# A change to a kernel

A Trainium2 kernel in raw Bass. Each change is traced through the code before it is run; then its result is given, and at the end why.

## The inputs

From the reference program:

~~~python
D_MODEL = 1024
BATCH = 1
SEQ = 512
DEPTH = 1
CHUNK = 64
MIX_WIDTH = D_MODEL
LRU_WIDTH = MIX_WIDTH // 2
ATT_WIDTH = MIX_WIDTH - LRU_WIDTH
LRU_BLOCKS = 8
LRU_BLOCK_W = LRU_WIDTH // LRU_BLOCKS
CONV_W = 4
LRU_C = 8.0
ATT_HEADS = 8
ATT_HEAD_DIM = ATT_WIDTH // ATT_HEADS
Q_BLOCK = 128
D_FF = -(-8 * D_MODEL // (3 * 256)) * 256
IN_COLS = 2 * LRU_WIDTH + 3 * ATT_WIDTH
EPS = 1e-6
GRID_W = 64
HEAD_DIM = 64
NA_HEADS = 8
NA_KH_MAX = 8
NA_KW = 16
NA_QBLK = 16
NA_BAND = 2 * NA_KW
NA_W = NA_HEADS * HEAD_DIM
GQA_HEADS = 8
GQA_KV_HEADS = 2
GQA_QBLK = 128
ROPE_THETA = 10000.0
GQA_Q_W = GQA_HEADS * HEAD_DIM
GQA_KV_W = GQA_KV_HEADS * HEAD_DIM
MEM_TOKENS = 256
MEM_HEADS = 4
MEM_HEAD_DIM = 128
MEM_W = MEM_HEADS * MEM_HEAD_DIM
N_BRANCH = 3
BRANCH_WIDTH = 512
GATE_W = N_BRANCH * D_MODEL
IN_W = 3 * NA_W + GQA_Q_W + 2 * GQA_KV_W + MEM_W + GATE_W
N_EXPERTS = 16
EC_CAPACITY_FACTOR = 2
D_FF_EXPERT = 1024
LN_EPS = 1e-5
RMS_EPS = 1e-6
NEG_INF = -1e30
def setup_inputs(seed=0):
    out = dict(first_inputs(seed))
    for name, value in second_inputs(seed + 1).items():
        if name != "x":
            out[name + "_2"] = value
    return out
def setup_inputs(seed=0):
    import zlib
    import numpy as np
    out = dict(_drawn_inputs(seed))
    spreads = {}
    factors = {'b_rg': 8.0,
     'b_ig': 8.0,
     'b_gate_2': 8.0,
     'na_rpb_2': 28.167,
     'gqa_q_gain_2': 8.0,
     'gqa_k_gain_2': 8.0,
     'ln2_b_2': 2.751}
    for name, (base, spread) in spreads.items():
        noise = np.random.default_rng([zlib.crc32(name.encode()), seed]).standard_normal(out[name].shape)
        drawn = base * np.exp(spread * noise) if base else spread * noise
        out[name] = __import__('jax').numpy.asarray(drawn.astype(out[name].dtype))
    for name, factor in factors.items():
        out[name] = (out[name] * factor).astype(out[name].dtype)
    return out
~~~

## The kernel

This version passes the check below. Parts that the changes do not touch are left out, as marked.

~~~python
from contextlib import ExitStack
import numpy as np
import concourse.bass as bass
from concourse import mybir
P = 128
S = 512
D = 1024
KT = D // P
TT = S // P
UC = 256
DFF = 2816
E = 16
CAP = 64
DFE = 1024
M = 256
QE = 4
RS = 8
# ... lines 18 to 24 left out
AX = mybir.AxisListType.X
C_ID, C_LT, C_NEG, C_NAM, C_ONE, C_TC = 0, 128, 256, 384, 480, 608
# ... lines 27 to 29 left out
V_GMIX, V_GFFN, V_CW, V_CB, V_BRG, V_BIG, V_LAM, V_GLRU, V_GATT, V_BG, V_GQ = 0, 8, 16, 32, 36, 40, 44, 48, 52, 56, 80
V_N = 80 + 128
class Step:
    def __init__(self, kind, counts, after=None, kw=None, dst=None, src=None,
                 u=None, w=None, c0=0, K=KT, mode=None, evac=None, nt=S, row0=0, who=(), r0=0,
                 dh=None, dl=None, nf=0, T=TT, k0=0, cols=UC, scale=None, perm=False, f32=False, const=1.0, n0=0,
                 d=0, grow=None, rows=None,
                 att=None, h=0, half=0, n=0, hs=(), qt=(), nkt=(), a=None):
        self.kind, self.counts, self.after, self.kw, self.dst, self.src = kind, counts, after, kw, dst, src
        self.u, self.w, self.c0, self.K, self.mode, self.evac = u, w, c0, K, mode, evac
        self.nt, self.row0, self.who, self.r0 = nt, row0, who, r0
        self.dh, self.dl, self.nf, self.T, self.scale = dh, dl, nf, T, scale
        self.perm, self.f32, self.const, self.n0 = perm, f32, const, n0
        self.d, self.grow, self.rows = d, grow, rows
# ... lines 44 to 48 left out
    at = {}
    for st in plan:
        st.at = dict(at)
        for s, n in st.counts.items():
            at[s] = at.get(s, 0) + n
        st.end = dict(at)
    return at
def build(nc, x, w_in, w_out, w_ffn_in, w_ffn_out, mem, w_in2, w_memkv, w_branch, w_out2, w_router,
# ... lines 57 to 59 left out
    def at(name, kb, shape, dt=F32):
        return nc.alloc_sbuf_tensor_at(name, shape, dt, offset=base + int(kb * 1024), align_bytes=32)
    def sem(name):
        return ctx.enter_context(nc.semaphore(name))
# ... lines 64 to 66 left out
    X2T = at("X2T", 0, [P, KT, S])
# ... lines 68 to 92 left out
    MEMT = at("MEMT", R0 + 40, [P, 2, D])
# ... lines 94 to 100 left out
    FG = at("FG", R0 + 16, [P, 2, S])
    FP = at("FP", R0 + 20, [P, 2, S])
    VB = at("VB", R0 + 32, [P, 4, 2, 512])
    QG = at("QG", R0 + 16, [P, 4, S])
    KG = at("KG", R0 + 24, [P, 2, S])
# ... lines 106 to 112 stand in the diff
    B48 = at("B48", 160.5, [P, 8, 8, 48])
    CST = at("CST", 176.5, [P, C_N1])
    VEC = at("VEC", 180, [P, V_N])
    ST = at("ST", 181, [P, 128])
    MKT = at("MKT", 181.5, [P, 4, M])
# ... lines 118 to 125 left out
    IDB = at("IDB", 0, [P, E * CAP])
    OHT = at("OHT", 4, [P, TT, QE * CAP], F32R)
    XS = at("XS", 8, [P, KT, QE, CAP])
    SS = at("SS", 24, [P, 2, S], F32R)
    HT = at("HT", 28, [P, 2, KT, CAP])
    GUS = at("GUS", 36, [CAP, 4 * 512])
    LOH = at("LOH", 44, [CAP, 4 * 512])
    SG = at("SG", 52, [CAP, DFE])
    YHM = at("YHM", 56, [P, 2, D], F32R)
    YLM = at("YLM", 197.5, [P, 2, D], F32R)
    IOTA = at("IOTA", 205.5, [P, S])
    GCOL = at("GCOL", 180.8125, [P, E])
    ICOL = at("ICOL", 180.875, [P, E])
    LN2R = at("LN2R", 0, [P, 2, D])
    AF = at("AF", 56, [E, S])
# ... lines 141 to 147 stand in the diff
    ps = [ctx.enter_context(nc.psum_tensor(f"bank{i}", [P, 512], F32)) for i in range(8)]
    LIN, SB, TR, PV = ps[0:3], ps[3:5], ps[5:7], ps[7]
    TXB = [TR[0], TR[1], SB[0], SB[1]]
    ident = CST[:, C_ID:C_ID + P]
    ones = CST[:, C_ONE:C_ONE + P]
    def vec(c, n=1):
        return VEC[:, c:c + n]
# ... lines 155 to 161 stand in the diff
    consts_in, mem_in, rows_in, b48_in, xre_in, out_in, bd_in, bd0, moe_in = (
        sem(n) for n in "consts_in mem_in rows_in b48_in xre_in out_in bd_in bd0 moe_in".split())
    xd = nc.dram_tensor("x_saved", (S, D), F32, kind="Internal").ap().rearrange("(t p) d -> p t d", p=P)
    win_rpb = nc.dram_tensor("win_rpb", (16, 120, 48), F32, kind="Internal").ap()
# ... lines 166 to 171 stand in the diff
            e.wait_ge(s[name], v)
    plan = []
    units, results, txs = [], [], []
    narrow = []
    lin_of, prev_of = [], []
    def add(kind, counts, **kw):
        st = Step(kind, counts, **kw)
        plan.append(st)
        return st
    def unit(w, c0, K, mode, evac, dst=None, src="x", nt=S, row0=0, k0=0, split=False, **kw):
# ... lines 182 to 197 left out
        st = add("unit", counts, u=len(units), w=w, c0=c0, K=K, mode=mode, evac=evac, dst=dst, src=src,
                 nt=nt, row0=row0, who=sh, r0=len(results), k0=k0, cols=512 if mode == "wide" else UC, kw=kw)
        units.append(st)
        take_banks(st)
        st.now = (0,) if split else range(nres)
# ... lines 203 to 216 left out
    def tx(src, dh, dl, nf, T, scale=None, perm=False, f32=False, const=1.0, **kw):
        st = add("tx", dict(tx_ps=nf, tx_hi=nf, tx_lo=0 if f32 else nf), src=src, dh=dh, dl=dl, nf=nf,
                 T=T, scale=scale, perm=perm, f32=f32, const=const, n0=len(txs), kw=kw)
        txs.extend([st] * nf)
        return st
# ... lines 222 to 265 left out
    rms(X, XN, D, ready=x_in)
    tx(XN, XH, XL, KT, TT, scale=V_GMIX, feeds="x")
# ... lines 268 to 292 left out
        st = add("lnorm", dict(res=1, evA=1, yn=1), after=qkv[1], who=["act"], r0=len(results))
# ... lines 294 to 299 left out
    last = attention("stick", 4, 4, fill, lambda i: qkv[i // 8])
    rms(YT, YT, 512, after=last)
# ... lines 302 to 305 left out
    rms(X, XN, D, after=plan[-1])
    tx(XN, XH, XL, KT, TT, scale=V_GFFN, feeds="x")
# ... lines 308 to 361 left out
    tx(GQT, QG, None, 4, TT, f32=True, const=0.125, loose=True)
    tx(KVT, KG, None, 2, TT, f32=True, twice=True, loose=True)
    gq = plan[-1]
# ... lines 365 to 373 left out
        whole(branch(2, j))
    y_done = (na_last, gl, ml)
    add("msplit", dict(ms_hi=KT, ms_lo=KT), after=plan[-1])
    for k0 in (0, 4):
# ... lines 378 to 386 stand in the diff
    for st, r in results:
        a += st.who[r] == "act"
        d += st.who[r] == "dve"
        res_shares.append((a, d))
    tx_free = []
    h = l = 0
    for st in txs:
# ... lines 394 to 398 left out
    def bank_free(e, st, n):
        if prev_of[n] is not None:
# ... lines 401 to 406 left out
    class Chain:
        def __init__(self, e, name):
            self.e, self.s, self.n = e, sem(name), 0
        def link(self, ins):
            ins.then_inc(self.s, 1)
            self.n += 1
            self.e.wait_ge(self.s, self.n)
# ... lines 414 to 417 left out
        def need(self, value):
            self.e.wait_ge(self.s, value)
    def pieces(a, b):
        bank = TR[b][:, :].rearrange("p (k q) -> p k q", k=2)
# ... lines 422 to 433 left out
    def evacuated(e, n):
        a, d = res_shares[n]
        if a:
            e.wait_ge(s["evA"], a)
        if d:
            e.wait_ge(s["evD"], d)
# ... lines 440 to 485 left out
    def layer_norm_act(act, end):
        wait(act, "ms", end)
        nc.scalar.activation(ST[:, 4:8], ST[:, 97:105:2], ACT.Sqrt,
                             bias=CST[:, C_EPS5:C_EPS5 + 1]).then_inc(s["sd"], 1)
    def layer_norm_stats(link, tiles):
        V = nc.vector
# ... lines 492 to 500 stand in the diff
        ins.then_inc(s["ms"], 1)
        wait(dve, "sd", end)
# ... lines 503 to 514 stand in the diff
    ringed = [n for n in range(NX + RS) if n not in ONCE]
    (used, oht, ssr, gth, xsc, ev_lo, ev, su, hm, tp, hc, yh, yl, sct, acc) = (
        sem(n) for n in "used oht ssr gth xsc ev_lo ev su hm tp hc yh yl sct acc".split())
    GU = [LIN[0], LIN[1], LIN[2], PV]
    XG = [SB[0], SB[1], GU[2], GU[3]]
    YB = [SB, TR]
    HB = TR[0]
# ... lines 522 to 535 left out
    def experts_sp(sp):
        wait(sp, "w_lo", total)
        wait(sp, "pv", total)
        def load(p, n, first):
            i, c = divmod(n, CH)
            slot = weight_slot(n, first)
            landed = once_in[n] if place(n, first) is None else ring_in[place(n, first) % RS]
            if c < 16:
                row = (QE * p + 2 * i + c // 8) * 8 + c % 8
                src = gu_v[:, bass.ds(row, 1), :].rearrange("p a f -> p (a f)")
                sp.dma_start(slot, src).then_inc(landed, 16)
            else:
                row = (QE * p + 2 * i + (c - 16) // 4) * 4 + c % 4
                src = dn_v[:, bass.ds(row, 1), :, :].rearrange("p a k d -> p (a k) d")
                sp.dma_start(slot.rearrange("p (k d) -> p k d", k=2), src).then_inc(landed, 16)
        def body(p, first, last):
            if first:
# ... lines 553 to 559 stand in the diff
                sp.wait_ge(used, ringed[n - NX - RS] + 1 if first and n < NX + 2 * RS else 2 * CH * p + n - RS + 1)
                load(p, n, first)
        quads(sp, body)
        for t in range(TT):
            sp.wait_ge(s["nrm"], total["nrm"] + t + 1)
            sp.dma_start(out[0].rearrange("(t p) d -> t p d", p=P)[t], X[:, t, :]).then_inc(out_in, 16)
        sp.wait_ge(out_in, 16 * TT)
    def experts_pool(pool):
        pool.wait_ge(gth, 4 * QUADS)
        for i in range(2):
# ... lines 570 to 582 stand in the diff
                A(YHM[:, e, 512 * h:512 * h + 512], YB[e][h][:, :], ACT.Copy,
                  scale=GCOL[:, bass.ds(x, 1)]).then_inc(yh, 1)
        def body(p, first, last):
            for n in range(2 * CH):
                i, c = divmod(n, CH)
                C, x = 2 * CH * p + n, QE * p + 2 * i
# ... lines 589 to 591 left out
                if n == 0:
                    for b in range(4):
                        act.wait_ge(gth, 4 * p + b + 1)
                        A(XS[:, 2 * b:2 * b + 2, :, :],
                          XG[b][:, :].rearrange("p (k e c) -> p k e c", k=2, e=QE), ACT.Copy).then_inc(xsc, 1)
                if c in (8, 16):
# ... lines 598 to 600 left out
                    for b in range(4):
                        A(LOH[:, 512 * b:512 * b + 512], GU[b][CAP:P, :], ACT.Copy).then_inc(ev_lo, 1)
                if c in (9, 17):
# ... lines 604 to 606 left out
                    A(SG[:, :], GUS[:, 0:DFE], ACT.Silu).then_inc(su, 1)
                if c in (11, 19):
                    act.wait_ge(tp, x + c // 8)
                    A(HT[:, c // 8 - 1, :, :], HB[:, :].rearrange("p (f c) -> p f c", c=CAP),
                      ACT.Copy).then_inc(hc, 1)
                if c == 20:
                    act.wait_ge(used, C)
                    outputs(x, 0)
        quads(act, body)
        act.wait_ge(used, 2 * CH * QUADS)
        outputs(E - 1, 1)
# ... lines 618 to 625 stand in the diff
        dve.wait_ge(s["afp"], 1)
        link(V.tensor_reduce(ST[:, 4:8], LGT[:, :, :], AX, ALU.add))
        link(V.reciprocal(ST[:, 8:12], ST[:, 4:8]))
# ... lines 629 to 649 stand in the diff
            for h in range(2):
                dve.wait_ge(yh, 2 * x + h + 1)
                c = slice(512 * h, 512 * h + 512)
                V.scalar_tensor_tensor(YLM[:, e, c], YB[e][h][:, :], GCOL[:, bass.ds(x, 1)],
                                       YHM[:, e, c].bitcast(F32), ALU.mult, ALU.subtract).then_inc(yl, 1)
        def one_hot_tokens(p):
            for t in range(TT):
                ins = V.tensor_scalar(OHT[:, t, :], IDB[:, bass.ds(p * QE * CAP, QE * CAP)],
                                      CST[:, C_TC + t:C_TC + t + 1], None, ALU.is_equal)
            ins.then_inc(oht, 1)
        def accumulate(g, k):
            dve.wait_ge(sct, 8 * g + k + 1)
            xs = X[:, k // 2, 512 * (k % 2):512 * (k % 2) + 512]
            V.tensor_tensor(xs, TR[k % 2][:, :], xs, ALU.add).then_inc(acc, 1)
        def body(p, first, last):
            for n in range(2 * CH):
# ... lines 666 to 682 left out
                if c == 12:
                    if not (first and i == 0):
                        dve.wait_ge(sct, 8 * (2 * p + i))
                    for e in range(2):
                        ins = V.tensor_scalar(SS[:, e, :], IOTA[:, :], ICOL[:, bass.ds(QE * p + 2 * i + e, 1)],
                                              None, ALU.is_equal)
                    ins.then_inc(ssr, 1)
                if n == 14 and not last:
# ... lines 691 to 727 stand in the diff
            for d in range(KT):
                o = XG[d // 2][:, d % 2 * 256:d % 2 * 256 + 256]
                for t in range(TT):
                    T.matmul(o, X2H[:, t, d * P:d * P + P], OHT[:, t, :], start=t == 0, stop=False)
                    ins = T.matmul(o, X2L[:, t, d * P:d * P + P], OHT[:, t, :], start=False, stop=t == TT - 1)
                if d % 2:
                    ins.then_inc(gth, 1)
        def scatter(g, k, experts):
            t, c = slice(k // 2 * P, k // 2 * P + P), slice(512 * (k % 2), 512 * (k % 2) + 512)
# ... lines 737 to 746 left out
        def body(p, first, last):
            for n in range(2 * CH):
# ... lines 749 to 784 left out
                if c in (11, 18):
# ... lines 786 to 791 left out
                    T.matmul(HB[:, 0:CAP], SG[:, 0:P], ident[0:CAP, 0:CAP], start=True, stop=True)
                    for f in range(1, KT):
                        ins = T.transpose(HB[:, CAP * f:CAP * f + CAP], SG[:, f * P:f * P + P], ident[0:CAP, 0:CAP])
                    ins.then_inc(tp, 1)
            if not last:
                pe.wait_ge(yl, 2 * (QE * p + 3))
# ... lines 798 to 803 stand in the diff
    block = ctx.enter_context(nc.Block())
    xv = x[0].rearrange("(t p) d -> t p d", p=P)
    @block.sync
    def _(sp):
        for t in range(TT):
            sp.dma_start(X[:, t, :], xv[t]).then_inc(x_in[t], 16)
        landed_v = []
        for st in plan:
            if st.kind == "band":
                landed_v.append(st)
            if st.kind == "unit":
                u, K = st.u, st.K
                if u >= 2:
                    sp.wait_ge(s["w_lo"], u - 1)
                dst = RAW[:, u % 2, :K * st.cols].rearrange("p (k c) -> p k c", c=st.cols)
                if st.evac == "ffn":
                    for g in range(2):
                        src = st.w[:, g * DFF + st.c0:g * DFF + st.c0 + P].rearrange("(k p) c -> p k c", p=P)
                        sp.dma_start(dst[:, :, g * P:g * P + P], src).then_inc(raw_in[u % 2], 16)
                else:
                    src = st.w[st.row0:st.row0 + K * P, st.c0:st.c0 + st.cols].rearrange("(k p) c -> p k c", p=P)
                    for h in range(2):
                        kk = slice(h * K // 2, (h + 1) * K // 2)
                        sp.dma_start(dst[:, kk, :], src[:, kk, :]).then_inc(raw_in[u % 2], 16)
                while landed_v:
                    v = landed_v.pop()
                    wait(sp, "evA", v.at)
                    wait(sp, "evD", v.at)
                    cols = slice(256 * v.half, 256 * v.half + 256)
                    for cb, bs in enumerate((0, 8, 24, 32)):
                        for b in range(2):
                            for a in range(2):
                                sp.dma_start(VB[(2 * b + a) * 32:(2 * b + a) * 32 + 32, cb, :, cols],
                                             VN[a * 64 + bs:a * 64 + bs + 32, b::2, cols]).then_inc(s["band"], 16)
                if u == 1:
                    sp.dma_start(MEMT[:, :, :], mem[0].rearrange("(t p) d -> p t d", p=P)).then_inc(mem_in, 16)
            elif st is router:
                experts_sp(sp)
    @block.gpsimd
    def _(pool):
        pool_chain = Chain(pool, "pool_chain")
        pool.memset(BD[:, :, :, :], 0.0).then_inc(bd0, 1)
        pool.wait_ge(bd0, 1)
        for w, wd in enumerate((w_rg, w_ig)):
            for q in range(2):
                pool.dma_start(BD[q * 64:q * 64 + 64, w, :, q * 64:q * 64 + 64],
# ... lines 850 to 855 stand in the diff
                pool.dma_start(GFIN[:, :], rows[0].partition_broadcast(P)).then_inc(rows_in, 16)
            elif st.kind == "save":
                wait(pool, "nrm", st.at)
                pool.dma_start(xd, X[:, :, :]).then_inc(s["saved"], 16)
            elif st.kind == "reload":
                wait(pool, "res", st.at)
                pool.dma_start(X[:, :, :], xd).then_inc(xre_in, 16)
            elif st.kind == "rope":
                t = st.half
                pool.wait_ge(s["rxn"], t + 1)
# ... lines 866 to 880 stand in the diff
                                            ALU.mult).then_inc(s["xal"], 1)
                experts_pool(pool)
            elif st is txx:
                wait(pool, "saved", st.at)
                wait(pool, "tx_lo", st.end)
# ... lines 886 to 889 left out
            elif st.kind == "N":
                a, c = st.a, 24 + 2 * (st.a.n % 2)
                pool.wait_ge(s["rcp"], st.end["rcp"])
                for j in range(2):
                    pb = PB[:, a.n % 2, j, :a.nkt[j] * P]
                    ins = nc.gpsimd.tensor_scalar(pb, pb, ST[:, c + j:c + j + 1], 1.0, ALU.mult, ALU.mult)
                ins.then_inc(s["pn"], 1)
    @block.scalar
    def _(act):
        chain = Chain(act, "act_chain")
        link = chain.link
        A = nc.scalar.activation
        act.dma_start(CST[:, :], consts[:, 0:C_N1]).then_inc(consts_in, 16)
# ... lines 903 to 905 left out
        def split_hi(u):
# ... lines 907 to 910 left out
            if u >= 2:
                act.wait_ge(s["res"], units[u - 1].r0)
            A(WH[:, u % 2, :n], RAW[:, u % 2, :n], ACT.Copy).then_inc(s["w_hi"], 1)
        def evacuate(st, now):
# ... lines 915 to 917 left out
            if st.evac == "gate":
                wait(act, "band", now.at)
            for r in now.now:
                n, who = st.r0 + r, st.who[r]
                bank = LIN[lin_of[n]]
                if st.evac == "ffn" and r == 1:
                    act.wait_ge(s["evD"], res_shares[n][1])
                    f = st.kw["f"]
                    A(AH[:, f, :], FP[:, f % 2, :], ACT.Copy).then_inc(s["act_hi"], 1)
                if who != "act":
                    continue
                act.wait_ge(s["res"], n + 1)
                if st.evac == "ffn":
                    ins = A(FG[:, st.kw["f"] % 2, :], bank[:, :], ACT.Silu)
                elif st.evac == "gate":
                    wait(act, "evD", now.at)
                    ins = A(GT[:, r, :], bank[:, :], ACT.Tanh, scale=0.5,
                            bias=vec(V_BG + 8 * st.kw["g"] + 2 * st.kw["j"] + r))
# ... lines 936 to 942 left out
                ins.then_inc(s["evA"], 1)
        def pre_scores(a):
# ... lines 945 to 947 left out
            for j in range(2):
# ... lines 949 to 953 left out
                A(SE[:, n % 2, j, :nk], score_bank(a, j)[:, :nk], ACT.Sigmoid).then_inc(s["e_ab"], 1)
        def exponentials(a):
            n = a.n
            if n >= 2:
                act.wait_ge(s["tr"], n - 1)
                wait(act, "rcp", a.at, 1)
            for j in range(2):
# ... lines 961 to 964 left out
                A(PB[:, n % 2, j, :nk], src, ACT.Exp, bias=ST[:, 16 + c:17 + c],
                  accum_out=ST[:, 20 + c:21 + c]).then_inc(s["p"], 1)
        for st in plan:
# ... lines 968 to 973 left out
            elif k == "tx":
                for f in range(st.nf):
# ... lines 976 to 979 left out
                    scale = st.const if st.scale is None else vec(st.scale + f)
                    A(dst, src, ACT.Copy, scale=scale).then_inc(s["tx_hi"], 1)
            elif k == "rms":
                for t in range(TT):
# ... lines 984 to 987 left out
                    else:
                        wait(act, "evD", st.at, TT - 1 - t)
# ... lines 990 to 996 left out
                A(ST[:, 4:8], ST[:, 0:4], ACT.Sqrt, scale=1.0 / st.d, bias=eps6).then_inc(s["sd"], 1)
# ... lines 998 to 1001 left out
            elif k == "lgate":
                for c in range(4):
                    for w, dst in enumerate((LR, LI)):
                        act.wait_ge(s["gmm"], 2 * c + w + 1)
                        A(dst[:, c, :], (SB, TR)[c % 2][w][:, :], ACT.Sigmoid,
                          bias=vec((V_BRG, V_BIG)[w] + c)).then_inc(s["sig"], 1)
# ... lines 1008 to 1065 left out
    def _(dve):
        chain = Chain(dve, "dve_chain")
        link = chain.link
        V = nc.vector
# ... lines 1070 to 1077 left out
        def evacuate(st, now):
# ... lines 1079 to 1081 left out
            for r in now.now:
# ... lines 1083 to 1092 left out
                    V.tensor_tensor(FP[:, f % 2, :], bank[:, :], FG[:, f % 2, :], ALU.mult).then_inc(s["evD"], 1)
# ... lines 1094 to 1099 left out
                    V.tensor_tensor(xs, shaped(st, bank), xs, ALU.add).then_inc(s["evD"], 1)
# ... lines 1101 to 1105 left out
                    V.scalar_tensor_tensor(xs, xs, ALPHA, shaped(st, bank), ALU.mult, ALU.add).then_inc(s["evD"], 1)
                elif st.evac == "branch":
# ... lines 1108 to 1110 left out
                        V.scalar_tensor_tensor(m, g, 1.0, bank[:, :], ALU.add, ALU.mult).then_inc(s["evD"], 1)
                    else:
                        link(V.scalar_tensor_tensor(g, g, 1.0, bank[:, :], ALU.add, ALU.mult))
                        V.tensor_tensor(m, m, g, ALU.add).then_inc(s["evD"], 1)
                else:
                    V.tensor_copy(st.dst(r), shaped(st, bank)).then_inc(s["evD"], 1)
# ... lines 1117 to 1138 left out
        def maxima(a):
            n, v = a.n, [0, 0]
            for i in range(0 if a.att == "na" else 2, 3):
                for j in range(2):
# ... lines 1143 to 1159 left out
                    else:
                        V.tensor_reduce(ST[:, 16 + c:17 + c], src, AX, ALU.max, negate=True).then_inc(s["mx"], 1)
                        continue
                    v[j] = chain.sign(ins)
        def output(a):
            n = a.n
            if a.att == "stick":
                dve.wait_ge(s["pv"], n + 1)
                V.tensor_copy(YT[:, a.qt[0], 64 * a.hs[0]:64 * a.hs[0] + P].rearrange("p (j c) -> p j c", j=2),
                              PV[:, 0:2 * P].rearrange("p (j c) -> p j c", j=2)[:, :, :64]).then_inc(s["o"], 1)
                return
            src, hi, lo = features(a)
            dve.wait_ge(s["ohi"], a.o.end["ohi"])
            V.tensor_tensor(lo, src, hi.bitcast(F32), ALU.subtract).then_inc(s["o"], 1)
        def reciprocals(st):
# ... lines 1175 to 1177 left out
            wait(dve, "pn", st.at, 1)
            V.reciprocal(ST[:, 24 + c:26 + c], ST[:, 20 + c:22 + c]).then_inc(s["rcp"], 1)
        def rope(st):
            H = 10
            xn, t12, _ = rope_views()
            wait(dve, "evA", st.after.end)
            wait(dve, "evD", st.after.end)
# ... lines 1185 to 1192 left out
            V.tensor_scalar(ST[:, 104:114], ST[:, 104:114], 1.0 / 64, None, ALU.mult).then_inc(s["rms_q"], 1)
# ... lines 1194 to 1200 left out
            V.tensor_tensor(xn[:, 8:10, :], xn[:, 8:10, :],
                            vec(V_GQ + 64, 64).unsqueeze(1).to_broadcast([P, 2, 64]), ALU.mult).then_inc(s["rxn"], 1)
# ... lines 1203 to 1205 left out
        for st in plan:
# ... lines 1207 to 1214 left out
            elif k == "tx" and not st.f32:
                for f in range(st.nf):
                    dve.wait_ge(s["tx_hi"], tx_free[st.n0 + f][0])
# ... lines 1218 to 1227 left out
                    ins.then_inc(s["tx_lo"], 1)
            elif k == "rms":
                wait(dve, "sd", st.end)
                V.reciprocal(ST[:, 8:12], ST[:, 4:8]).then_inc(s["rc"], 1)
                wait(dve, "rc", st.end)
                if st.grow is not None:
                    dve.wait_ge(rows_in, 16)
                for t in range(TT):
                    r = ST[:, 8 + t:9 + t]
                    if st.grow is None:
                        ins = V.tensor_scalar(st.dst[:, t, :], st.src[:, t, :], r, None, ALU.mult)
                    else:
                        ins = V.scalar_tensor_tensor(st.dst[:, t, :], st.src[:, t, :], r, st.grow[:, :],
                                                     ALU.mult, ALU.mult)
                    ins.then_inc(s["nrm"], 1)
                if "ready" in st.kw:
# ... lines 1244 to 1250 stand in the diff
                V.tensor_scalar(vec(V_BG, 24), vec(V_BG, 24), 0.5, None, ALU.mult)
                link(V.memset(LX[:, :, 0:3], 0.0))
                for c in range(4):
                    link(V.tensor_scalar(LC[:, c, :], LX[:, c, 0:S], vec(V_CW + 4 * c), vec(V_CB + c),
                                         ALU.mult, ALU.add))
# ... lines 1256 to 1261 left out
            elif k == "ldecay":
                dve.wait_ge(s["lexp"], 1)
                link(V.tensor_tensor(ST[:, 32:36], ST[:, 32:36], ST[:, 36:40], ALU.add))
                V.tensor_scalar(ST[:, 40:44], ST[:, 32:36], 8.0, None, ALU.mult)
                V.tensor_scalar(ST[:, 44:48], ST[:, 32:36], -8.0, None, ALU.mult).then_inc(s["lgl"], 1)
# ... lines 1267 to 1280 left out
            elif k == "lnorm":
                wait(dve, "evA", st.end)
# ... lines 1283 to 1285 left out
            elif k == "lsplit":
                dve.wait_ge(s["yn"], 1)
                for c in range(4):
                    dve.wait_ge(s["yhi"], c + 1)
                    V.scalar_tensor_tensor(XL[:, c, :], YL_[:, c, :], vec(V_GLRU + c), XH[:, c, :].bitcast(F32),
                                           ALU.mult, ALU.subtract).then_inc(s["ylo"], 1)
# ... lines 1292 to 1295 left out
            elif k == "C" and st.counts["ptD"]:
# ... lines 1297 to 1301 left out
                ins.then_inc(s["ptD"], 1)
# ... lines 1303 to 1306 left out
            elif k == "msplit":
                for f in range(KT):
                    wait(dve, "ms_hi", st.at, -f - 1)
                    V.scalar_tensor_tensor(XL[:, f, :], MG[:, f, :], 0.5, XH[:, f, :].bitcast(F32),
                                           ALU.mult, ALU.subtract).then_inc(s["ms_lo"], 1)
        experts_dve(dve, chain)
    @block.tensor
    def _(pe):
        T = nc.tensor
        pe.wait_ge(consts_in, 32)
        def product(st, now):
# ... lines 1318 to 1323 left out
            if st.evac == "branch":
                wait(pe, "o", y_done[st.kw["g"]].end)
# ... lines 1326 to 1333 left out
            if step_by is None:
                wait(pe, "tx_lo", st.at)
                wait(pe, "ms_lo", st.at)
            else:
                wait(pe, "tx_lo", fresh.at)
                wait(pe, "ms_lo", fresh.at)
# ... lines 1340 to 1344 left out
            for r in now.now:
# ... lines 1346 to 1373 left out
                ins.then_inc(s["res"], 1)
# ... lines 1375 to 1406 left out
        for st in plan:
# ... lines 1408 to 1412 left out
            elif k == "tx":
                if "landed" in st.kw:
                    pe.wait_ge(*st.kw["landed"])
# ... lines 1416 to 1422 left out
                for f in range(st.nf):
                    n = st.n0 + f
                    if f >= 4:
                        hi, lo = tx_free[n - 4]
                        pe.wait_ge(s["tx_hi"], hi)
                        if lo:
                            pe.wait_ge(s["tx_lo"], lo)
                    if "norm" in st.kw:
                        t, g = divmod(f, 2)
                        wait(pe, "nrm", st.kw["norm"].at, -t - 1)
                        for i in range(4):
# ... lines 1434 to 1443 stand in the diff
                        if "twice" in st.kw:
                            for half in (TXB[n % 4][0:64, q], TXB[n % 4][64:P, q]):
                                ins = T.matmul(half, st.src[:, t, f * 64:f * 64 + 64], ident, start=True, stop=True)
                            continue
                        ins = T.transpose(TXB[n % 4][:, q], st.src[:, t, f * P:f * P + P], ident)
                    ins.then_inc(s["tx_ps"], 1)
            elif k == "lgate":
# ... lines 1451 to 1453 left out
                for c in range(4):
                    for w in range(2):
                        if c >= 2:
                            pe.wait_ge(s["sig"], 2 * (c - 2) + w + 1)
                        T.matmul((SB, TR)[c % 2][w][:, :], BD[:, w, c, :], LC[:, c, :],
                                 start=True, stop=True).then_inc(s["gmm"], 1)
            elif k == "lnorm":
# ... lines 1461 to 1464 left out
                ins.then_inc(s["res"], 1)
            elif k == "S":
                wait(pe, "evA", st.after.end)
                wait(pe, "evD", st.after.end)
                wait(pe, "band", st.after.end)
                wait(pe, "tx_hi", st.after.end)
# ... lines 1471 to 1474 left out
            elif k == "T":
                pe.wait_ge(s["p"], 2 * st.a.n + 2)
                if st.a.att != "stick":
                    pe.wait_ge(s["pn"], st.a.norm.end["pn"])
# ... lines 1479 to 1484 left out
            elif k == "O":
                a = st.a
                wait(pe, "ptA", a.c.end)
                wait(pe, "ptD", a.c.end)
                wait(pe, "o", st.at)
                for kt in range(a.nkt[0] if a.att != "stick" else 0):
                    first, last = kt == 0, kt == a.nkt[0] - 1
# ... lines 1492 to 1521 left out
    for at, f in ((C_COS, np.cos), (C_SIN, np.sin)):
# ... lines 1523 to 1525 left out
def kernel(**inputs):
# ... lines 1527 to 1536 left out
    rows = np.concatenate([a["norm_final"][None], a["ln1_g_2"], a["ln1_b_2"], a["ln2_g_2"], a["ln2_b_2"]])
# ... lines 1538 to 1549 left out
~~~

## The check

Each version is built for the chip and then run in the instruction-level simulator with its race detector on. The run must end, and the outputs must be finite and agree with the reference within bounds. A version can fail by a data race, a semaphore race, a deadlock, NaN or inf, wrong values, a read of memory that it has not written, or a refusal by the build. The simulator fills memory that was never written with NaN and refuses most reads of bytes that still belong to an earlier tile.

## Change 1, to the kernel above

~~~diff
--- before.py
+++ after.py
@@ -106,7 +106,12 @@
     QM = at("QM", R0 + 32, [P, 4, S])
     RT = at("RT", 181.5, [P, 3, 640])
     GFIN = at("GFIN", R0 + 16, [P, D])
-    LNR = at("LNR", 64, [P, 2, D])
+    LNR = at("LNR", 52, [P, 2, D])
+    T1 = at("T1", 16, [P, TT, D])
+    LGP = at("LGP", 32, [P, S])
+    SEL = at("SEL", 34, [P, E])
+    RB = at("RB", 52, [E, E, CAP])
+    LNC = at("LNC", 180.9375, [P, 2, KT])
     GT = at("GT", 76, [P, 2, S])
     MG = at("MG", R0 + 48, [P, KT, S])
     X = at("X", 160.5, [P, TT, D])
@@ -141,7 +146,7 @@
     VAL = at("VAL", 58, [E, 2 * CAP])
     IDX = at("IDX", 58.5, [E, 2 * CAP])
     IDU = at("IDU", 59, [E, CAP], U32)
-    WR = at("WR", 60, [P, KT, E])
+    WR = at("WR", 60, [P, KT, 32])
     LGT = at("LGT", 61, [P, TT, E])
     X2H = at("X2H", 64, [P, TT, D], F32R)
     X2L = at("X2L", 80, [P, TT, D], F32R)
@@ -155,7 +160,7 @@
     raw_in = [sem(f"raw_in{i}") for i in range(2)]
     names = """w_hi w_lo res evA evD act_hi act_lo tx_ps tx_hi tx_lo ms sd rc nrm conv gmm sig
                lexp lgl lt lm2 lsq lin lrec ysq yn yhi ylo qk mx e_ab msk p tr ptA ptD pv o rope rxn rope_p
-               ms_hi ms_lo saved band x2h x2l xal lgp lgs afp af top ixp icc rcp pn ohi""".split()
+               ms_hi ms_lo saved band x2h x2l xal lgp lgs afp af top ixp icc rcp pn ohi t1 nrmp xt_ps xt lgc lg2""".split()
     names.extend(["rms_q", "rsd_q"])
     s = {n: sem(n) for n in names}
     x_in = [sem(f"x_in{t}") for t in range(TT)]
@@ -166,6 +171,7 @@
     win_in = sem("win_in")
     rows2_in = sem("rows2_in")
     wr_in = sem("wr_in")
+    lnc_in = sem("lnc_in")
     def wait(e, name, values, less=0):
         v = values.get(name, 0) - less
         if v > 0:
@@ -378,9 +384,8 @@
         for j in range(2):
             unit(w_out2[0], 512 * j, 4, "wide", "accX" if k0 else "mixX", k0=k0, row0=P * k0)
     last_mix = plan[-1]
-    ln1 = add("ln", dict(ms=1, sd=1, rc=1, nrm=TT), rows=LNR, after=plan[-1])
-    tx2 = tx(X, X2T, None, KT, TT, f32=True, norm=ln1)
-    router = add("router", dict(lgp=1, xal=TT))
+    ln1 = add("ln", dict(ms=1, sd=1, rc=1, t1=TT, nrm=TT - 1, nrmp=1), after=plan[-1])
+    router = add("router", dict(xt_ps=KT, xt=KT, lgp=1, xal=TT))
     total = number(plan)
     res_shares = []
     a = d = 0
@@ -492,9 +497,18 @@
         for t in tiles:
             V.bn_stats(ST[:, 48 + 12 * t:54 + 12 * t], X[:, t, 0:512])
             link(V.bn_stats(ST[:, 54 + 12 * t:60 + 12 * t], X[:, t, 512:1024]))
-    def layer_norm_dve(dve, link, end, rows_, landed, value, tiles=range(TT)):
+    def layer_norm_dve(dve, link, end, rows_, landed, value):
         V = nc.vector
-        layer_norm_stats(link, tiles)
+        layer_norm_stats(link, range(TT))
+        layer_norm_moments(dve, end)
+        dve.wait_ge(landed, value)
+        for t in range(TT):
+            link(V.scalar_tensor_tensor(X[:, t, :], X[:, t, :], ST[:, 96 + 2 * t:97 + 2 * t],
+                                        rows_[:, 0, :], ALU.subtract, ALU.mult))
+            V.scalar_tensor_tensor(X[:, t, :], X[:, t, :], ST[:, 8 + t:9 + t],
+                                   rows_[:, 1, :], ALU.mult, ALU.add).then_inc(s["nrm"], 1)
+    def layer_norm_moments(dve, end):
+        V = nc.vector
         for t in range(TT):
             ins = V.bn_aggr(ST[:, 96 + 2 * t:98 + 2 * t],
                             ST[:, 48 + 12 * t:60 + 12 * t].rearrange("p (i c) -> p i c", i=2))
@@ -503,12 +517,6 @@
         V.reciprocal(ST[:, 8:12], ST[:, 4:8]).then_inc(s["rc"], 1)
         wait(dve, "rc", end)
         wait(dve, "ms", end)
-        dve.wait_ge(landed, value)
-        for t in range(TT):
-            link(V.scalar_tensor_tensor(X[:, t, :], X[:, t, :], ST[:, 96 + 2 * t:97 + 2 * t],
-                                        rows_[:, 0, :], ALU.subtract, ALU.mult))
-            V.scalar_tensor_tensor(X[:, t, :], X[:, t, :], ST[:, 8 + t:9 + t],
-                                   rows_[:, 1, :], ALU.mult, ALU.add).then_inc(s["nrm"], 1)
     QUADS, CH, NX = E // QE, 24, len(ONCE)
     ring_in = [sem(f"ring_in{i}") for i in range(RS)]
     once_in = {n: sem(f"once_in{n}") for n in ONCE}
@@ -553,7 +561,7 @@
                 for n in ringed:
                     load(p, n, first)
                 wait(sp, "res", total)
-                sp.dma_start(WR[:, :, :], w_router[0].rearrange("(k p) e -> p k e", p=P)).then_inc(wr_in, 16)
+                sp.dma_start(WR[:, :, 0:E], w_router[0].rearrange("(k p) e -> p k e", p=P)).then_inc(wr_in, 16)
                 for n in ONCE:
                     load(p, n, first)
             for n in range(NX + RS if first else 0, 2 * CH):
@@ -570,13 +578,23 @@
             pool.dma_start(LN2R[:, i, :], rows[3 + i].partition_broadcast(P)).then_inc(rows2_in, 16)
     def experts_act(act, chain):
         A = nc.scalar.activation
-        wait(act, "nrm", total)
-        for t in range(TT):
-            A(X2H[:, t, :], X[:, t, :], ACT.Copy).then_inc(s["x2h"], 1)
         wait(act, "pv", total)
         act.dma_start(IOTA[:, :], consts[:, C_IOTA:C_IOTA + S]).then_inc(moe_in, 16)
+        act.wait_ge(lnc_in, 32)
+        for k in range(KT):
+            act.wait_ge(s["xt_ps"], k + 1)
+            A(X2T[:, k, :], TXB[k % 4][:, :], ACT.Identity, scale=LNC[:, 0, k:k + 1],
+              bias=LNC[:, 1, k:k + 1]).then_inc(s["xt"], 1)
+        act.wait_ge(s["lgp"], 1)
+        A(LGP[:, :], PV[:, :], ACT.Copy).then_inc(s["lgc"], 1)
         act.wait_ge(s["lgs"], 1)
         A(LGT[:, :, :], LGT[:, :, :], ACT.Exp).then_inc(s["afp"], 1)
+        for t in range(TT):
+            if t < TT - 1:
+                wait(act, "nrm", total, TT - 2 - t)
+            else:
+                act.wait_ge(s["nrmp"], 1)
+            A(X2H[:, t, :], X[:, t, :], ACT.Copy).then_inc(s["x2h"], 1)
         act.wait_ge(s["icc"], 1)
         def outputs(x, e):
             for h in range(2):
@@ -618,8 +636,8 @@
         layer_norm_act(act, {k: v + 1 for k, v in total.items()})
     def experts_dve(dve, chain):
         V, link = nc.vector, chain.link
-        dve.wait_ge(s["lgp"], 1)
-        lg = PV[:, 0:TT * E].rearrange("p (t e) -> p t e", e=E)
+        dve.wait_ge(s["lg2"], 1)
+        lg = LIN[0][:, 0:TT * E].rearrange("p (t e) -> p t e", e=E)
         link(V.tensor_reduce(ST[:, 0:4], lg, AX, ALU.max))
         V.tensor_tensor(LGT[:, :, :], lg, ST[:, 0:4].unsqueeze(2).to_broadcast([P, TT, E]),
                         ALU.subtract).then_inc(s["lgs"], 1)
@@ -629,21 +647,34 @@
         V.tensor_tensor(LGT[:, :, :], LGT[:, :, :], ST[:, 8:12].unsqueeze(2).to_broadcast([P, TT, E]),
                         ALU.mult).then_inc(s["af"], 1)
         dve.wait_ge(s["ixp"], 1)
+        dve.wait_ge(s["nrmp"], 1)
         link(V.tensor_copy(AF[:, :], SB[0][0:E, :]))
         for i in range(CAP // 8):
             r = slice(8 * i, 8 * i + 8)
             link(V.max(VAL[:, r], AF[:, :]))
-            V.max_index(IDU[:, r], VAL[:, r], AF[:, :])
-            link(V.match_replace(AF[:, :], VAL[:, r], AF[:, :], -1.0))
+            found = V.max_index(IDU[:, r], VAL[:, r], AF[:, :])
+            if i < CAP // 8 - 1:
+                link(V.match_replace(AF[:, :], VAL[:, r], AF[:, :], -1.0))
+        link(found)
+        link(V.tensor_copy(IDX[:, 0:CAP], IDU[:, :]))
+        def diagonal(e0, e1):
+            n = e1 - e0
+            return V.tensor_tensor(RB[:, e0:e1, :], IDX[:, 0:CAP].unsqueeze(1).to_broadcast([E, n, CAP]),
+                                   ident[0:E, e0:e1].unsqueeze(2).to_broadcast([E, n, CAP]), ALU.mult)
+        diagonal(0, QE).then_inc(s["top"], 1)
+        diagonal(QE, E)
         V.tensor_copy(VAL[:, CAP:2 * CAP], VAL[:, 0:CAP])
-        V.tensor_copy(IDX[:, 0:CAP], IDU[:, :])
         V.tensor_copy(IDX[:, CAP:2 * CAP], IDU[:, :]).then_inc(s["top"], 1)
         dve.wait_ge(s["ixp"], 2)
-        V.tensor_copy(GCOL[:, :], SB[1][:, 0:E])
-        V.tensor_copy(ICOL[:, :], SB[1][:, E:2 * E])
-        for h in range(2):
-            ins = V.tensor_copy(IDB[:, 512 * h:512 * h + 512], LIN[h][:, :])
-        ins.then_inc(s["icc"], 1)
+        for t in range(TT):
+            ins = V.tensor_scalar(OHT[:, t, :], LIN[1][:, 0:QE * CAP], CST[:, C_TC + t:C_TC + t + 1], None,
+                                  ALU.is_equal)
+        ins.then_inc(oht, 1)
+        dve.wait_ge(s["ixp"], 3)
+        V.tensor_copy(GCOL[:, :], TR[0][:, 0:E])
+        V.tensor_copy(ICOL[:, :], TR[0][:, E:2 * E])
+        V.tensor_copy(IDB[:, 256:512], TR[0][:, 256:512])
+        V.tensor_copy(IDB[:, 512:1024], TR[1][:, :]).then_inc(s["icc"], 1)
         dve.wait_ge(s["icc"], 1)
         wait(dve, "xal", total)
         def outputs(x, e):
@@ -691,37 +722,49 @@
                     dve.wait_ge(gth, 4 * p + 4)
                     one_hot_tokens(p + 1)
         dve.wait_ge(moe_in, 16)
-        one_hot_tokens(0)
         quads(dve, body)
         outputs(E - 1, 1)
         for k in range(2 * TT):
             accumulate(E // 2 - 1, k)
         dve.wait_ge(acc, 8 * (E // 2))
         layer_norm_dve(dve, link, {k: v + 1 for k, v in total.items()}, LN2R, rows2_in, 32)
-    def affinities(t):
-        nc.tensor.wait_ge(s["tx_hi"], tx2.at["tx_hi"] + 2 * t + 2)
-        for k in range(KT):
-            ins = nc.tensor.matmul(PV[:, E * t:E * t + E], X2T[:, k, t * P:t * P + P], WR[:, k, :],
-                                   start=k == 0, stop=k == KT - 1)
-        if t == TT - 1:
-            ins.then_inc(s["lgp"], 1)
     def experts_pe(pe):
         T = nc.tensor
-        for name in ("o", "evA", "evD", "p", "ptA", "ptD"):
+        for name in ("o", "evA", "evD", "p", "ptA", "ptD", "tx_hi", "tx_lo"):
             wait(pe, name, total)
-        affinities(TT - 1)
+        def affinities(k):
+            g = slice(32 * (k % 4), 32 * (k % 4) + 32)
+            pe.wait_ge(s["xt"], k + 1)
+            return T.matmul(PV[g, :], WR[:, k, :], X2T[:, k, :], start=k < 4, stop=k >= 4)
+        pe.wait_ge(s["t1"], TT)
+        pe.wait_ge(wr_in, 16)
+        for k in range(KT):
+            if k >= 4:
+                pe.wait_ge(s["xt"], k - 3)
+            for t in range(TT):
+                ins = T.transpose(TXB[k % 4][:, t * P:t * P + P], T1[:, t, k * P:k * P + P], ident)
+            ins.then_inc(s["xt_ps"], 1)
+            if k >= 4:
+                affinities(k - 4)
+        for k in range(4, KT):
+            ins = affinities(k)
+        ins.then_inc(s["lgp"], 1)
+        pe.wait_ge(s["lgc"], 1)
+        for t in range(TT):
+            ins = T.matmul(LIN[0][:, E * t:E * t + E], LGP[:, t * P:t * P + P], SEL[:, :], start=True, stop=True)
+        ins.then_inc(s["lg2"], 1)
         pe.wait_ge(s["af"], 1)
         for t in range(TT):
             ins = T.transpose(SB[0][0:E, t * P:t * P + P], LGT[:, t, :], ident)
         ins.then_inc(s["ixp"], 1)
         pe.wait_ge(s["top"], 1)
-        T.transpose(SB[1][:, 0:E], VAL[:, :], ident[0:E, 0:E])
-        T.transpose(SB[1][:, E:2 * E], IDX[:, :], ident[0:E, 0:E])
-        for e in range(E):
-            ins = T.matmul(LIN[e // 8][:, (e % 8) * CAP:(e % 8 + 1) * CAP],
-                           ident[0:E, e:e + 1].to_broadcast([E, P]), IDX[:, 0:CAP], start=True, stop=True)
-        ins.then_inc(s["ixp"], 1)
-        pe.wait_ge(s["icc"], 1)
+        rb = RB[:, :, :].rearrange("p e c -> p (e c)")
+        T.matmul(LIN[1][:, 0:256], ones[0:E, :], rb[:, 0:256], start=True, stop=True).then_inc(s["ixp"], 1)
+        pe.wait_ge(s["top"], 2)
+        T.transpose(TR[0][:, 0:E], VAL[:, :], ident[0:E, 0:E])
+        T.transpose(TR[0][:, E:2 * E], IDX[:, :], ident[0:E, 0:E])
+        T.matmul(TR[0][:, 256:512], ones[0:E, :], rb[:, 256:512], start=True, stop=True)
+        T.matmul(TR[1][:, :], ones[0:E, :], rb[:, 512:1024], start=True, stop=True).then_inc(s["ixp"], 1)
         pe.wait_ge(s["x2l"], TT)
         def gather(p):
             pe.wait_ge(oht, p + 1)
@@ -798,6 +841,7 @@
                 pe.wait_ge(ev, 4 * (QE * p + 4))
                 gather(p + 1)
         gather(0)
+        pe.wait_ge(s["icc"], 1)
         quads(pe, body)
         for k in range(2 * TT):
             scatter(E // 2 - 1, k, E)
@@ -850,6 +894,9 @@
                                wd[0].rearrange("(c q) i o -> q i c o", q=2)[q]).then_inc(bd_in, 16)
         for q in range(16):
             pool.dma_start(win_rpb[q], bass.AP(rpb.tensor, rpb.offset + 15 - q, [[31, 120], [1, 48]])).then_inc(win_in, 16)
+        for i in range(2):
+            with nc.allow_non_contiguous_dma(reason="a column per partition"):
+                pool.dma_start(LNC[:, i, :], rows[1 + i].rearrange("(k p) -> p k", p=P)).then_inc(lnc_in, 16)
         for st in plan:
             if st is fin:
                 wait(pool, "evD", st.at)
@@ -866,15 +913,19 @@
                 rotate(nc.gpsimd, pool_chain.link, t, rope_views()[2], 1, (C_SIN, C_COS),
                        ALU.add).then_inc(s["rope_p"], 1)
             elif st is ln1:
-                wait(pool, "ms_lo", st.at)
+                wait(pool, "res", st.at)
                 for i in range(2):
                     pool.dma_start(LNR[:, i, :], rows[1 + i].partition_broadcast(P)).then_inc(rows_in, 16)
+                pool.wait_ge(rows_in, 48)
+                pool.wait_ge(s["t1"], TT)
+                last = X[:, TT - 1, :]
+                pool_chain.link(nc.gpsimd.tensor_tensor(last, T1[:, TT - 1, :], LNR[:, 0, :], ALU.mult))
+                nc.gpsimd.tensor_tensor(last, last, LNR[:, 1, :], ALU.add).then_inc(s["nrmp"], 1)
             elif st is router:
                 for t in range(TT):
                     pool.wait_ge(s["x2h"], t + 1)
                     nc.gpsimd.tensor_tensor(X2L[:, t, :], X[:, t, :], X2H[:, t, :].bitcast(F32),
                                             ALU.subtract).then_inc(s["x2l"], 1)
-                wait(pool, "tx_hi", st.at)
                 pool.wait_ge(s["x2l"], TT)
                 for t in range(TT):
                     nc.gpsimd.tensor_scalar(X[:, t, :], X[:, t, :], ALPHA, 1.0, ALU.mult,
@@ -1244,7 +1295,17 @@
                     split_lo(0)
             elif k == "ln":
                 wait(dve, "evD", st.at)
-                layer_norm_dve(dve, link, st.end, st.rows, rows_in, 48, tiles=())
+                layer_norm_moments(dve, st.end)
+                V.memset(WR[:, :, E:], 0.0)
+                V.tensor_reduce(SEL[:, :], ident.rearrange("p (g e) -> p e g", g=4)[:, 0:E, :], AX, ALU.add)
+                for t in range(TT):
+                    V.tensor_scalar(T1[:, t, :], X[:, t, :], ST[:, 96 + 2 * t:97 + 2 * t], ST[:, 8 + t:9 + t],
+                                    ALU.subtract, ALU.mult).then_inc(s["t1"], 1)
+                dve.wait_ge(rows_in, 48)
+                for t in range(TT - 1):
+                    dve.wait_ge(s["t1"], t + 1)
+                    link(V.tensor_tensor(X[:, t, :], T1[:, t, :], LNR[:, 0, :], ALU.mult))
+                    V.tensor_tensor(X[:, t, :], X[:, t, :], LNR[:, 1, :], ALU.add).then_inc(s["nrm"], 1)
             elif k == "conv":
                 wait(dve, "evA", st.after.end)
                 wait(dve, "evD", st.after.end)
@@ -1434,10 +1495,6 @@
                             c = slice((4 * g + i) * P, (4 * g + i + 1) * P)
                             ins = T.transpose(TXB[n % 4][:, i * P:i * P + P], st.src[:, t, c], ident)
                         ins.then_inc(s["tx_ps"], 1)
-                        if st is tx2 and g == 1 and t:
-                            pe.wait_ge(wr_in, 16)
-                            wait(pe, "o", total)
-                            affinities(t - 1)
                         continue
                     for t in range(st.T):
                         q = slice(t * P, t * P + P)
~~~

### Trace

1. Hunks in order.
- LNR moves from 64 to 52 KiB. New: T1 (16), LGP (32), SEL (34), RB (52), LNC (180.9375).
- WR becomes [P, KT, 32].
- New semaphores: t1, nrmp, xt_ps, xt, lgc, lg2, lnc_in.
- Step `ln1` counts t1=4, nrm=3, nrmp=1. tx2 goes, and the router step counts xt_ps and xt.
- The layer norm splits into moments and apply.
- SP loads WR[:, :, 0:E].
- ACT builds X2T from TXB, copies PV to LGP, and makes X2H after Exp.
- DVE reads logits from LIN[0], builds RB, makes the first OHT from LIN[1], and fills GCOL, ICOL and IDB from TR.
- PE transposes T1, runs the router product in four quadrants of PV, sums with SEL, and broadcasts RB with `ones`.
- Pool loads LNC and normalises X tile 3.
- The DVE `ln` branch and the tx loop change.

2. Space. VEC is 208*4 = 832 B, ending at 180.8125. GCOL and ICOL take 64 B each, to 180.9375. LNC is 2*8*4 = 64 B and ends at 181, where ST starts. WR is 8*32*4 = 1024 B, 60 to 61, and LGT starts at 61. LNR covers 52 to 60, T1 16 to 32, LGP 32 to 34. Nothing overlaps among simultaneous users in the printed list.

3. Do the new buffers overwrite live data from the mix? `wait(dve, "evD", st.at)` precedes the DVE writes, and the last units are evacuated by DVE after `res`. The PE reads of weights and activations are therefore complete. Pool loads LNR after `wait(pool, "res", st.at)`, which also covers them. The addresses of the ONCE slots and R0 are in omitted lines, so a clash with the ONCE loads cannot be judged.

4. The T1 values are `(X - ST[96+2t]) * ST[8+t]`, mean and reciprocal deviation. `layer_norm_moments` waits `rc` and `ms` first. The removed statistics call had `tiles=()`, an empty loop. For the final norm, `layer_norm_dve` still runs all four tiles of stats.

5. The nrm counts. ln1 gives 3 and total = N. ACT waits N-2, N-1, N for t = 0, 1, 2, and `nrmp` for t = 3. The final norm raises N+1 to N+4, matching SP's `total["nrm"] + t + 1`.

6. X tile 3. Pool waits rows_in 48 (16 from GFIN, 32 from LNR) and t1 = 4, so DVE has finished reading X[3]. Its product is linked before the add. Could the early rows_in increments satisfy the older `rows_in, 16` wait? The LNR DMAs are issued only after all `res`, which depends on the normalised rows. Closed.

7. X scaling lost `wait(pool, "tx_hi", ...)`. PE now reads T1, not X. Scaling waits x2l = 4, hence x2h = 4, hence nrm and nrmp; DVE's X writes are done. That wait has no reader left to protect.

8. TXB ring. k = 0..3 write TR0, TR1, SB0, SB1 after the totals o, evA, evD, p, ptA, ptD, tx_hi, tx_lo. k = 4 waits xt 1, k = 7 waits xt 4: each bank's copy has completed. ACT waits xt_ps k+1, and the first four need nothing from ACT, so no cycle arises. LNC is complete at `lnc_in` 32: two DMAs, both required.

9. Router product. Affinities 0..3 run in trips k = 4..7 with start=True at partitions 0, 32, 64, 96; 4..7 follow with start=False on the same quadrants. Does one start clear another's partial sum? The Trainium skill's PSUM page gives the zero region as bank by written quadrants, and M = 32 fills exactly one. Start partition 96 is a legal column tile by the TensorE page. Groups accumulate correctly, and all 128 rows by 512 columns of PV are written.

10. WR columns 16..31. DVE's memset precedes the t1 increments in DVE's FIFO, and PE waits t1 = 4 and wr_in 16. SP writes only columns 0..15, disjoint bytes. SEL[p, e] sums ident[p, 32g+e] over g, so it is 1 where p % 32 = e. LIN[0][token, e] then sums the four quadrant partials. Shapes: LGP slice [128,128], SEL [128,16], output columns 16t..16t+15. The layout equals the former `lg`.

11. PV is read by ACT after lgp. LIN[0] is written after lgc and read by DVE after lg2. SB[0] takes LGT transposes; its last TXB use, k = 6, was copied, since `affinities(7)` waited xt 8.

12. AF and RB overlay LNR. `dve.wait_ge(s["nrmp"], 1)` precedes them, closing Pool's reads; DVE's own are closed by the `link` of its first `tensor_reduce`, which comes after them. Skipping the last match_replace changes only AF, not read again. `link(found)` orders IDU before the IDX copy, and that copy is linked before `diagonal`.

13. Broadcast. RB[r, e, c] = IDX[r, c] * (r == e). Summing over 16 partitions with `ones` gives IDX[e, c] on every partition, provided the constant block holds 1.0, as named; its fill is omitted. Four experts make 256 columns in LIN[1]. After top 2, TR[0] takes columns 0..31 and 256..511 and TR[1] takes 512. Later starts clear bits, not data, and none of these accumulate.

14. IDB[:, 0:256] is no longer written. Is it read? `one_hot_tokens(0)` is gone; remaining calls use p+1 >= 1, offset 256 or more. The first OHT comes from LIN[1] after ixp 2 and raises oht to 1, the value gather(0) needs. OHT at 4..8 overlays X2T[2..3], whose PE reads ended before lgp.

15. gather(0) may run before icc. It writes SB0, SB1, LIN2 and PV, while DVE reads TR0 and TR1: distinct banks. PE waits icc before the quads reuse TR and LIN. ACT waits icc before writing SG over RB or reading GCOL. XS overlays T1 only after gth, which needs x2l = 4 and so every T1 reader.

16. Wait cycle check. DVE needs lg2 (PE), PE needs xt and lgc (ACT), ACT needs lgp and lgs, then nrm and nrmp. DVE's nrm needs rows_in, Pool needs t1 and res. Each points backwards, so the graph is acyclic. X2H after Exp delays no producer of lgs.

17. The Pool LNC DMA reads scattered elements, [128, 8] each, about 1024 short runs, inside the allow block. Slow but ordered by lnc_in.

18. No fault appears in the printed lines. The riskiest new access is the four interleaved quadrant groups in PV, closed by `g = slice(32 * (k % 4), ...)` with a per-quadrant zero region. Next is RB over LNR, closed by the nrmp wait. Remaining doubt lies in omitted slot addresses and builder limits. The forecast is a pass.

Verdict before the run: it passes the check (chance of passing: 80 in 100).

### Result

The version passed the check. It also gave the right result on a Trainium2 chip.

## Why change 1 passed

A near version failed with a data race:

~~~text
PsumBankConflict: PSUM bank conflict (core 0): DVE READ(bank1) and the earlier PE WRITE(bank1) both use PSUM bank 1, partitions 0-31, and nothing orders them: the earlier instruction is PE instruction #5296 and engine DVE is only synchronized with PE instructions through #5293.
Prior Instruction I-13027 :  PE Matmult out=[dt.float32@bank1_set+256:[[512, 128], [1, 256]]] in=[dt.float32@RB_101_set+256:[[1024, 16], [1, 256]], dt.float32@CST_107_set+480:[[870, 16], [1, 128]]] start_tensor_calc=True stop_tensor_calc=True tile_size=(32, 128) tile_position=(0, 0) 
[cut]
~~~

From that version to this one:

~~~diff
--- before.py
+++ after.py
@@ -674,5 +674,5 @@
         V.tensor_copy(GCOL[:, :], TR[0][:, 0:E])
         V.tensor_copy(ICOL[:, :], TR[0][:, E:2 * E])
-        V.tensor_copy(IDB[:, 256:512], LIN[1][:, 256:512])
+        V.tensor_copy(IDB[:, 256:512], TR[0][:, 256:512])
         V.tensor_copy(IDB[:, 512:1024], TR[1][:, :]).then_inc(s["icc"], 1)
         dve.wait_ge(s["icc"], 1)
@@ -764,5 +764,5 @@
         T.transpose(TR[0][:, 0:E], VAL[:, :], ident[0:E, 0:E])
         T.transpose(TR[0][:, E:2 * E], IDX[:, :], ident[0:E, 0:E])
-        T.matmul(LIN[1][:, 256:512], ones[0:E, :], rb[:, 256:512], start=True, stop=True)
+        T.matmul(TR[0][:, 256:512], ones[0:E, :], rb[:, 256:512], start=True, stop=True)
         T.matmul(TR[1][:, :], ones[0:E, :], rb[:, 512:1024], start=True, stop=True).then_inc(s["ixp"], 1)
         pe.wait_ge(s["x2l"], TT)
~~~

The easiest place to break was the broadcast of RB. DVE builds the first OHT from `LIN[1][:, 0:QE * CAP]` after ixp 2. PE needs only `pe.wait_ge(s["top"], 2)` before its next group. DVE raised top 2 before those reads, so nothing holds PE until they end.

The near version put `T.matmul(LIN[1][:, 256:512], ...)` in that group. The columns are disjoint but the bank is the same. The message names the write as I-13027, PE #5296, to bank1 at +256, from RB at +256. It reports a DVE read of bank1 synchronized only through PE #5293. Counting back over the two transposes, #5293 is the first broadcast, whose ixp increment DVE had awaited. The reads are likely the `tensor_scalar` ones.

Here the product goes to `TR[0][:, 256:512]`. LIN[1] then gets no PE write until after `pe.wait_ge(s["icc"], 1)`, and DVE raises icc after those reads. TR[0] is safe: ACT's last copy of it is covered by the wait in `affinities(4)`, and DVE reads it only after ixp 3.

The deciding rule is the PSUM page's: guard by bank and quadrant, not address. The message applies it to partitions 0-31.

The trace in hindsight. Steps 13 and 15 carry the forecast: they place the late products in TR and hold PE at icc. Neither asks whether PE may write LIN[1] while DVE builds OHT, which is the risk the near run exposes.

Step 15 is false in "XS overlays T1". XS is 8192 B per partition, 8 to 16 KiB, over `X2T[:, 4:8]`; T1 starts at 16. The readers of those X2T slices end before lgp. SS at 24 to 28 and HT at 28 to 32 overlay T1.

Step 8 is false in "the first four need nothing from ACT": they wait for the evA total, among others; those waits lie earlier, so no cycle follows.

Steps 3, 13 and 18 rested on omitted lines: slot addresses, the fill of `ones`, builder limits. The pass settles these doubts for this version.

To carry over. When a change splits one PSUM result into an early part and a late part, check that the late PE write does not use the bank another engine is still reading in the same quadrants, even at disjoint columns, unless a wait follows those reads.
